# A change to a kernel

A Trainium2 kernel in raw Bass. Each change is traced through the code before it is run; then its result is given, and at the end why.

## The inputs

From the reference program:

~~~python
D_MODEL = 1024
BATCH = 1
SEQ = 512
DEPTH = 1
MIX_WIDTH = D_MODEL
HEAD_DIM = 64
ATT_WIDTH = MIX_WIDTH // 2
ATT_HEADS = ATT_WIDTH // HEAD_DIM
IDX_HEADS = 4
IDX_DIM = HEAD_DIM
TOPK_MAX = 256
Q_BLOCK = 128
ROPE_THETA = 10000.0
INDEXER_SCALE = (IDX_HEADS ** -0.5) * (IDX_DIM ** -0.5)
SSD_WIDTH = MIX_WIDTH - ATT_WIDTH
SSD_HEAD_DIM = 64
SSD_HEADS = SSD_WIDTH // SSD_HEAD_DIM
SSD_GROUPS = 2
D_STATE = 64
CONV_WIDTH = 4
CONV_CH = SSD_WIDTH + 2 * SSD_GROUPS * D_STATE
CHUNK = 128
N_GROUPS_MOE = 4
EXPERTS_PER_GROUP = 4
N_EXPERTS = N_GROUPS_MOE * EXPERTS_PER_GROUP
TOP_K_IN_GROUP = 2
EXPERT_FF = 256
ALPHA = (2 * DEPTH) ** 0.25
BETA = (8 * DEPTH) ** -0.25
LN_EPS = 1e-5
IN_SPLIT_SIZES = (ATT_WIDTH, HEAD_DIM, HEAD_DIM, IDX_HEADS * IDX_DIM, IDX_DIM, IDX_HEADS, SSD_WIDTH, CONV_CH, SSD_HEADS)
IN_WIDTH = sum(IN_SPLIT_SIZES)
IN_SPLIT_POINTS = tuple(int(v) for v in np.cumsum(IN_SPLIT_SIZES)[:-1])
BLOCK = 128
EPS = 1e-6
MLA_HEADS = 8
MLA_NOPE = 64
def setup_inputs(seed=0):
    out = dict(first_inputs(seed))
    for name, value in second_inputs(seed + 1).items():
        if name != "x":
            out[name + "_2"] = value
    return out
def setup_inputs(seed=0):
    import zlib
    import numpy as np
    out = dict(_drawn_inputs(seed))
    spreads = {}
    factors = {'conv_b': 2.947,
     'b_route_group': 4.511,
     'b_route_expert': 4.594,
     'norm_attn_2': 4.921,
     'b_gate_2': 14.94,
     'norm_ckv_2': 3.734,
     'q_norm_mla_2': 5.187,
     'k_norm_mla_2': 4.442,
     'q_norm_dil_2': 4.383,
     'k_norm_dil_2': 5.154,
     'b_router_group_2': 19.601,
     'b_router_expert_2': 30.57,
     'norm_ffn_2': 6.447}
    for name, (base, spread) in spreads.items():
        noise = np.random.default_rng([zlib.crc32(name.encode()), seed]).standard_normal(out[name].shape)
        drawn = base * np.exp(spread * noise) if base else spread * noise
        out[name] = jnp.asarray(drawn.astype(out[name].dtype))
    for name, factor in factors.items():
        out[name] = (out[name] * factor).astype(out[name].dtype)
    return out
~~~

## The kernel

This version passes the check below. Parts that the changes do not touch are left out, as marked.

~~~python
from contextlib import ExitStack, nullcontext
import numpy as np
import concourse.bass as bass
from concourse import mybir
F32 = mybir.dt.float32
BF16 = mybir.dt.bfloat16
F32R = mybir.dt.float32r
I32 = mybir.dt.int32
U32 = mybir.dt.uint32
ALU = mybir.AluOpType
ACT = mybir.ActivationFunctionType
AX = mybir.AxisListType.X
P = 128
SEQ = 512
TT = SEQ // P
DM = 1024
KD = DM // P
# ... lines 18 to 31 left out
FF = 256
E1, G1 = 16, 4
E2, G2 = 32, 4
S1, S2 = 96, 64
W_SLOTS = 4
SLOTS_2 = 7
def most_tiles(experts, slots):
    return experts + 2 * SEQ // slots
SLOTS1, SLOTS2 = S1 * most_tiles(E1, S1), S2 * most_tiles(E2, S2)
VECS = [("dt_bias", 8), ("a_log", 8), ("d_skip", 8), ("ssd_norm_w", 512), ("ln1_g", DM), ("ln1_b", DM),
        ("b1", G1 + E1), ("ln2_g", DM), ("ln2_b", DM), ("norm_attn", DM), ("norm_ckv", 256),
        ("q_norm_mla", 96), ("k_norm_mla", 96), ("q_norm_dil", 192), ("k_norm_dil", 192),
        ("b_gate", 2 * DM), ("norm_ffn", DM), ("b2", G2 + E2)]
# ... lines 45 to 112 left out
class Core:
    def __init__(self, nc, ctx, d):
        self.nc, self.ctx, self.d = nc, ctx, d
        self.uid = 0
        self.held = ExitStack()
# ... lines 118 to 120 left out
        self.chunks_loaded = 0
        self.gather_sems = [ctx.enter_context(nc.semaphore(f"gathered{i}")) for i in range(4 + 2 * TT)]
    def sem(self, name):
        self.uid += 1
        sem = self.held.enter_context(self.nc.semaphore(f"{name}_{self.uid}"))
        self.held_sems.append(sem)
        return sem
    def lasting_sem(self, name):
        return self.ctx.enter_context(self.nc.semaphore(name))
    def retire(self):
        old = self.held, self.held_sems
        self.held, self.held_sems = ExitStack(), []
        return old
    def sb(self, ctx, name, shape, dt=F32, side="left"):
        return ctx.enter_context(self.nc.sbuf_tensor(name, shape, dt, side=side))
    def ps(self, ctx, name, shape=(P, 512), dt=F32):
        return ctx.enter_context(self.nc.psum_tensor(name, list(shape), dt))
    def turned_rows(self, ctx, name):
        self.rows_held = ctx.enter_context(ExitStack())
# ... lines 140 to 143 left out
    def next_pieces(self, eng, split):
        n = self.chunks_loaded - 2
# ... lines 146 to 148 left out
    def load_chunk(self, sp, chunk):
        slot = self.chunks_loaded % 2
        kd, width = chunk.shape[1:]
        sp.dma_start(self.w[:, slot, 0:kd, 0:width], chunk).then_inc(self.w_in[slot], 16)
        self.chunks_loaded += 1
# ... lines 154 to 161 left out
    def vec(self, name):
        a, w = VEC_AT[name]
        return self.d["vecs"][:, a:a + w]
# ... lines 165 to 172 left out
def transpose_split(k, name, src, dst, blocks):
    nc = k.nc
    with ExitStack() as s:
# ... lines 176 to 200 left out
def transpose_tiles(k, name, src, dst, blocks):
    nc = k.nc
    with ExitStack() as s:
# ... lines 204 to 234 left out
def place_block1(k, ctx):
    with ExitStack() as over:
        k.sb(over, "consts_kept", [P, CONST_AT["upto"][0]])
        k.w1_over_consts = k.sb(over, "e2_w1_6a", [P, 5 * 2 * FF])
    k.consts = k.sb(k.ctx, "consts", [P, NCONST])
    k.consts_b = k.sb(k.ctx, "consts_b", [P, NCONST_B], BF16)
    k.x1 = k.sb(k.ctx, "x_res", [P, TT, DM])
    k.row_stats = k.sb(k.ctx, "row_stats", [P, TT, 2, 6])
    k.logits = k.sb(k.ctx, "logits", [P, TT, G2 + E2])
    with ExitStack() as over:
        k.w1_over_rows = [k.sb(over, f"e2_w1_{i}", [P, KD * 2 * FF]) for i in (2, 3)]
# ... lines 246 to 255 left out
def front(k, ctx):
# ... lines 257 to 271 left out
        for tt in tiles:
            ins = dve.max(best[:, tt], scores[tt][:])
        step(ins)
        for tt in tiles:
# ... lines 276 to 279 left out
    with ExitStack() as s:
# ... lines 281 to 311 left out
        with nc.Block() as block:
            @block.sync
            def _(sp):
# ... lines 315 to 320 left out
                sp.dma_start(k.ssd_vec[:, 24:536], k.vec("ssd_norm_w")).then_inc(vec_in, 16)
# ... lines 322 to 640 left out
def attention(k, name, units, out, lanes=2, stats=None, sync=None, aside=None, retired=None, shared=False, fill=0):
# ... lines 642 to 658 left out
    with ExitStack() as s:
# ... lines 660 to 688 left out
        with nc.Block() as block:
# ... lines 690 to 694 left out
            def _(pool):
# ... lines 696 to 698 left out
                if retired is not None:
                    for sem in retired[1]:
# ... lines 701 to 818 left out
    if retired is not None:
        retired[0].close()
def state_space(k, ctx):
# ... lines 822 to 826 left out
    with ExitStack() as s2:
# ... lines 828 to 958 left out
                    pool.tensor_tensor(At[:, u % 2], bc(k.c("after"), 1, 4), bc(A[:, c, 4 * g:4 * g + 4], 2, P),
                                       ALU.mult).then_inc(at_ready, 1)
# ... lines 961 to 1130 left out
def out_rows(k, name, src, xT, tmp, vecs, loads, router, lg, rows, finished, scale=None, gain_cols=None, early=None, over_rows=None):
    nc, x1 = k.nc, k.x1
    centred = gain_cols is None
    W = lg.shape[-1]
    q0, READY = k.chunks_loaded - 2, 4
    gain, shift = vecs
    with ExitStack() as s:
# ... lines 1138 to 1155 left out
        with nc.Block() as block:
            @block.sync
            def _(sp):
# ... lines 1159 to 1165 left out
                if early:
                    early(sp)
                for tt in range(TT):
# ... lines 1169 to 1172 left out
                    sp.dma_start(rows[tt * P:(tt + 1) * P, :], finished(tt)).then_inc(k.rows_stored, 16)
# ... lines 1174 to 1288 left out
            def _(dve):
# ... lines 1290 to 1307 left out
                def logits_of(tt):
                    dve.wait_ge(logits, max(TT - 1, tt + 1))
                    bank = logits_bank(tt)
                    if centred:
                        step(dve.tensor_tensor(lg[:, tt, :], bank, bv[:], ALU.add))
                    else:
                        step(dve.scalar_tensor_tensor(lg[:, tt, :], bank, m[:, 3, tt:tt + 1], bv[:], ALU.mult, ALU.add))
# ... lines 1315 to 1328 left out
                for tt in range(TT):
# ... lines 1330 to 1339 left out
                    else:
# ... lines 1341 to 1343 left out
                        dve.tensor_scalar(m[:, 1, tt:tt + 1], m[:, 0, tt:tt + 1], 1.0 / DM, EPS, ALU.mult,
# ... lines 1345 to 1371 left out
        for tt in range(TT):
# ... lines 1373 to 1377 left out
def project(k, name, lhsT, chunks, evac, ahead=0, then=(), after=None, turn=None, aside=None, aside_act=None, load=None, ready=0, prefill=False):
# ... lines 1379 to 1383 left out
    q0 = k.chunks_loaded - ahead
# ... lines 1385 to 1387 left out
    with ExitStack() as s:
# ... lines 1389 to 1481 left out
                            if b >= 2:
                                pe.wait_ge(turn_out, b - 1)
                            for tt in range(TT):
                                a = turn_src(b // 4, tt, b % 4)
                                ins = pe.transpose(tbanks[b % 2][0:a.shape[1], tt * P:(tt + 1) * P], a, k.c("ident"))
                            ins.then_inc(turned, 1)
            @block.vector
            def _(dve):
                step = Chain(dve, step_d)
                if aside:
                    aside(dve, step)
                for i in range(n):
                    for tt in range(TT):
                        if tt < TT - 1:
                            dve.wait_ge(done, i * (TT - 1) + tt + 1)
                        else:
                            dve.wait_ge(piece_done, kd * (i + 1))
                        evac(dve, step, i, tt, banks[(i * TT + tt) % NBANK]).then_inc(free, 1)
                        dve.wait_ge(free, i * TT + tt + 1)
                    if i < afters:
                        if first:
                            first(dve, step, i).then_inc(first_done, 1)
                        else:
                            dve.sem_inc(first_done, 1)
                        if last:
                            dve.wait_ge(middle_done, i + 1)
                            last(dve, step, i)
                            dve.sem_inc(finished, 1)
def expert_weights(k, name, ctx):
    w1 = [k.sb(ctx, f"{name}_w1_{i}", [P, KD * 2 * FF]) for i in range(W_SLOTS)]
    w2 = [k.sb(ctx, f"{name}_w2_{i}", [P, 2 * DM]) for i in range(W_SLOTS)]
    w1_in, w2_in = ([k.sem(f"{name}_{n}{i}") for i in range(W_SLOTS)] for n in ("w1", "w2"))
    return w1, w2, w1_in, w2_in
def first_loads(sp, weights, slots, w_gu, w_dn):
    w1, w2, w1_in, w2_in = weights
    for e in slots:
        sp.dma_start(w1[e][:], w_gu[e]).then_inc(w1_in[e], 16)
        sp.dma_start(w2[e][:], w_dn[e]).then_inc(w2_in[e], 16)
def route(k, name, E, G, S, lg, ctx, loads, retired, rows, x_in):
    nc = k.nc
    PG, NT, W = E // G, most_tiles(E, S), G + E
    J = -(-SEQ // S) - 1
    k.gate = k.sb(ctx, f"{name}_gate", [P, 2, TT])
    k.slot = k.sb(ctx, f"{name}_slot", [P, 2, TT], U32)
    GROUPS = 2 if 2 * S == P else 1
    k.tok_of = k.sb(ctx, f"{name}_tok_of", [GROUPS * S, NT], U32)
    parts = rows.rearrange("t (m f) -> (t m) f", m=GROUPS)
    k.xg = [k.sb(ctx, f"{name}_xg{i}", [GROUPS * S, DM // GROUPS]) for i in range(2)]
    k.y_of = k.sb(ctx, f"{name}_y_of", [P, NT], U32) if 2 * S == P else None
    k.exp_of = k.sb(ctx, f"{name}_exp_of", [1, NT - E], I32)
    k.used = k.sb(ctx, f"{name}_used", [1, 1], I32)
    with ExitStack() as s:
        (group_max, group_sum, group_p, first_max, second_max, gap, gap_exp, pair_sum, share, key_max) = (
            k.sb(s, f"{name}_{n}", [P, TT]) for n in ("gmax", "gsum", "gp", "max1", "max2", "gap", "gapexp", "psum",
                                                      "share", "keymax"))
        g_diff, g_exp, g_key, g_hot = (k.sb(s, f"{name}_g{i}", [P, TT, G]) for i in range(4))
        mine, key, hot1, rest, hot2 = (k.sb(s, f"{name}_e{i}", [P, TT, PG]) for i in range(5))
        wide = k.sb(s, f"{name}_wide", [P, TT, G, PG])
        OH = k.sb(s, f"{name}_oh", [P, 2, TT, G, PG])
        picked = k.sb(s, f"{name}_picked", [P, 2, TT, E])
        M, ones, before = (k.sb(s, f"{name}_{n}", shape, BF16) for n, shape in (("m", [P, TT, E]), ("ones", [P, P]),
                                                                              ("before", [P, P])))
        full = k.sb(s, f"{name}_full", [P, J])
        above = k.sb(s, f"{name}_above", [P, E, J])
        past = k.sb(s, f"{name}_past", [P, 2, TT, J])
        extra, cum, base, zero = (k.sb(s, f"{name}_{n}", [P, E]) for n in ("extra", "cum", "base", "zero"))
        cmp = k.sb(s, f"{name}_cmp", [1, NT - E, E])
        tef = k.sb(s, f"{name}_tef", [1, NT - E])
        pos, q, over, tile, own, r, slotf = (k.sb(s, f"{name}_{n}", [P, 2, TT]) for n in ("pos", "q", "over", "tile",
                                                                                         "own", "r", "slotf"))
        ohr = k.sb(s, f"{name}_ohr", [P, 2, TT, S])
        ohj = k.sb(s, f"{name}_ohj", [P, 2, TT, NT])
        empty = k.sb(s, f"{name}_empty", [P, NT])
        rbank, totals, tbank = (k.ps(s, f"{name}_{n}") for n in ("rbank", "totals", "tbank"))
        (step_d, diff_ready, exp_ready, m_ready, rank_done, oh_ready, tok_done, bits_ready, xg_ready, tok_ready) = (
            k.sem(f"{name}_{n}") for n in ("step", "diff", "exp", "mready", "rank", "oh", "tok", "bits", "xg", "tokready"))
# ... lines 1558 to 1564 stand in the diff
                for sem in retired[1]:
                    pool.sem_clear(sem)
                for x in k.xg:
                    pool.memset(x[:], 0.0).then_inc(xg_ready, 1)
                pool.wait_ge(k.rows_stored, 16 * TT)
                pool.wait_ge(xg_ready, 2)
                pool.wait_ge(tok_ready, 1)
                for b in range(2):
                    pool.indirect_dma_start(k.xg[b][:], None, parts, bass.IndirectOffsetOnAxis(
                        ap=k.tok_of[:, b:b + 1], axis=0), bounds_check=GROUPS * SEQ - 1, oob_is_err=False).then_inc(x_in[b], 16)
            @block.tensor
            def _(pe):
                pe.wait_ge(bits_ready, 3)
                pe.wait_ge(m_ready, 1)
                flat = M[:].rearrange("p t e -> p (t e)")
                for tt in range(TT):
                    pe.matmul(totals[:, 0:E], ones[:], M[:, tt, :], start=(tt == 0), stop=(tt == TT - 1))
                pe.matmul(rbank[:, 0:TT * E], before[:], flat, start=True, stop=False)
                for tt in range(1, TT):
                    ins = pe.matmul(rbank[:, tt * E:TT * E], ones[:], flat[:, 0:(TT - tt) * E], start=False, stop=(tt == TT - 1))
                ins.then_inc(rank_done, 1)
                for j in range(2 * TT):
                    i, tt = divmod(j, TT)
                    if tt == 0:
                        pe.wait_ge(oh_ready, i + 1)
                    for g in range(1 if k.y_of is None else 2):
                        ins = pe.matmul(tbank[g * S:(g + 1) * S, 0:NT], ohr[:, i, tt, :], ohj[:, i, tt, :], start=(j == 0),
                                        stop=(j == 2 * TT - 1))
                ins.then_inc(tok_done, 1)
            @block.scalar
            def _(act):
                act.activation(ones[:], k.c("ones"), ACT.Copy).then_inc(bits_ready, 1)
                act.activation(before[:], k.c("before"), ACT.Copy).then_inc(bits_ready, 1)
                act.activation(full[:], k.c("iota")[:, 1:J + 1], ACT.Copy, scale=float(S)).then_inc(bits_ready, 1)
                act.wait_ge(diff_ready, 1)
                act.activation(g_exp[:], g_diff[:], ACT.Exp).then_inc(exp_ready, 1)
                act.wait_ge(diff_ready, 2)
                act.activation(gap_exp[:], gap[:], ACT.Exp).then_inc(exp_ready, 1)
            @block.vector
            def _(dve):
                step = Chain(dve, step_d)
                def first_best(x, best, down, key, onehot, n):
                    step(dve.reduce_max(best[:], x, AX))
                    step(dve.tensor_tensor(key, x, bc(best[:], 2, n), ALU.is_equal))
                    step(dve.tensor_tensor(key, key, down, ALU.mult))
                    step(dve.reduce_max(key_max[:], key, AX))
                    step(dve.tensor_tensor(onehot, key, bc(key_max[:], 2, n), ALU.is_equal))
                def down(n):
                    return bc(k.c("down")[:, P - n:P], 1, TT)
                def choose(i, hot):
                    step(dve.tensor_tensor(OH[:, i], bc(g_hot[:], 3, PG), bc(hot[:], 2, G), ALU.mult))
                step(dve.memset(zero[:], 0.0))
                gl = lg[:, :, 0:G]
                first_best(gl, group_max, down(G), g_key[:], g_hot[:], G)
                dve.tensor_tensor(g_diff[:], gl, bc(group_max[:], 2, G), ALU.subtract).then_inc(diff_ready, 1)
                step(dve.tensor_tensor(wide[:], lg[:, :, G:W].rearrange("p t (g e) -> p t g e", g=G),
                                       bc(g_hot[:], 3, PG), ALU.mult))
                step(dve.reduce_sum(mine[:], wide[:].rearrange("p t g e -> p t e g"), AX))
                first_best(mine[:], first_max, down(PG), key[:], hot1[:], PG)
                step(dve.scalar_tensor_tensor(rest[:], hot1[:], NEG, mine[:], ALU.mult, ALU.add))
                first_best(rest[:], second_max, down(PG), key[:], hot2[:], PG)
                choose(0, hot1)
                choose(1, hot2)
                flat = OH[:].rearrange("p i t g e -> p i t (g e)")
                dve.tensor_tensor(M[:], flat[:, 0], flat[:, 1], ALU.add).then_inc(m_ready, 1)
                dve.tensor_tensor(gap[:], second_max[:], first_max[:], ALU.subtract).then_inc(diff_ready, 1)
                both, pairs = OH[:].rearrange("p i t g e -> p (i t) (g e)"), picked[:].rearrange("p i t e -> p (i t) e")
                step(dve.tensor_tensor(pairs, both, bc(k.c("iota")[:, 0:E], 1, 2 * TT), ALU.mult))
                step(dve.reduce_sum(own[:], picked[:], AX))
                dve.wait_ge(bits_ready, 3)
                dve.wait_ge(rank_done, 1)
                step(dve.tensor_tensor(above[:], bc(totals[:, 0:E], 2, J), bc(full[:], 1, E), ALU.is_gt))
                step(dve.reduce_sum(extra[:], above[:], AX))
                step(dve.tensor_tensor_scan(cum[:], extra[:], zero[:], 0.0, ALU.add, ALU.add))
                step(dve.scalar_tensor_tensor(base[:], cum[:], E - 1.0, extra[:], ALU.add, ALU.subtract))
# ... lines 1640 to 1646 left out
                step(dve.tensor_scalar(over[:], q[:], 1.0, None, ALU.min))
                step(dve.tensor_tensor(tile[:], tile[:], own[:], ALU.subtract))
                step(dve.tensor_tensor(tile[:], tile[:], over[:], ALU.mult))
# ... lines 1650 to 1682 left out
    retired[0].close()
# ... lines 1684 to 1688 left out
def experts(k, name, E, S, x_in, rows, w_gu, w_dn, out_rows, weights, late, tail):
    nc = k.nc
    NT, R = most_tiles(E, S), W_SLOTS
    w1, w2, w1_in, w2_in = weights
    with ExitStack() as s:
# ... lines 1694 to 1699 left out
        y = [k.sb(s, f"{name}_y{i}", [S, DM]) for i in range(2)]
# ... lines 1701 to 1735 left out
        with nc.Block() as block:
            @block.sync
            def _(sp):
                used = sp.value_load(k.used[0:1, 0:1], min_val=E, max_val=NT)
                def load(e, i, b):
                    t = R * i + b
                    sp.wait_ge(gu_done, t - (R - 1))
                    sp.dma_start(w1[b][:], w_gu[bass.ds(e, 1)].rearrange("a p n -> (a p) n")).then_inc(w1_in[b], 16)
                    sp.wait_ge(w2_lo, t - (R - 1))
                    sp.dma_start(w2[b][:], w_dn[bass.ds(e, 1)].rearrange("a p n -> (a p) n")).then_inc(w2_in[b], 16)
# ... lines 1746 to 1750 left out
                first_loads(sp, weights, late, w_gu, w_dn)
# ... lines 1752 to 1759 left out
            def _(pool):
                used = pool.value_load(k.used[0:1, 0:1], min_val=E, max_val=NT)
                def tile(i, b, more):
                    t = R * i + b
                    if not isinstance(t, int) or t >= 2:
# ... lines 1765 to 1768 left out
                        pool.indirect_dma_start(xg[b % 2][:], None, rows, bass.IndirectOffsetOnAxis(
# ... lines 1770 to 1776 left out
            def _(pe):
# ... lines 1778 to 1787 left out
                def half(t, b, bank, n, signal):
                    for m in range(FF // P):
                        for c in range(KD):
                            for g in range(2):
                                w = c * 2 * FF + (n + m) * P + g * HD
                                ins = pe.matmul(bank[b % 2][g * HD:(g + 1) * HD, m * S:(m + 1) * S], w1[b][:, w:w + HD],
# ... lines 1794 to 1806 left out
                def tile(i, b, more):
                    t = R * i + b
                    pe.wait_ge(w1_in[b], 16 * i + 16)
# ... lines 1810 to 1818 left out
                    half(t, b, ubank, FF // P, gu_done)
# ... lines 1820 to 1826 left out
            def _(dve):
# ... lines 1828 to 1840 left out
                def tile(i, b, more):
# ... lines 1842 to 1846 left out
                    dve.tensor_tensor(w2_part(k.xl, b, 0), w2[b][:].rearrange("p (q n) -> p q n", q=4),
# ... lines 1848 to 1865 left out
            def _(act):
# ... lines 1867 to 1872 left out
                def take_y(i, b):
# ... lines 1874 to 1880 left out
                    act.dma_start(out_rows[bass.ds(t * S, S), :], y[b % 2][:]).then_inc(y_out[b % 2], 16)
                def tile(i, b, more):
# ... lines 1883 to 1889 left out
                    act.wait_ge(w2_in[b], 16 * i + 16)
                    if not isinstance(t, int) or t >= 2:
                        act.wait_ge(y_done, t - 1)
                    act.activation(w2_part(k.xh, b, 0), w2[b][:].rearrange("p (q n) -> p q n", q=4),
# ... lines 1894 to 1908 left out
def experts_moving(k, name, E, S, x_in, rows, w_gu, w_dn, out_rows, weights, late, tail):
    nc = k.nc
    w1, w2, w1_in, w2_in = weights
    NT, R = most_tiles(E, S), len(w1)
    slot = Slots(E, NT, R, 4)
    GROUPS, SLOTS = P // S, out_rows.shape[0]
    U = GROUPS * S
    FG = FF // GROUPS
    YG = DM // GROUPS
    with ExitStack() as s:
# ... lines 1919 to 1941 left out
        def parts_of(b):
            if not isinstance(w1[b], list):
                return [(w1[b], 0)]
            return [(part, sum(x.shape[1] for x in w1[b][:i])) for i, part in enumerate(w1[b])]
# ... lines 1946 to 1949 left out
        parts = rows.rearrange("t (m f) -> (t m) f", m=GROUPS)
# ... lines 1951 to 1953 left out
        halves = out_rows.rearrange("s (m f) -> (s m) f", m=GROUPS)
        with nc.Block() as block:
            @block.sync
            def _(sp):
                used = sp.value_load(k.used[0:1, 0:1], min_val=E, max_val=NT)
                def load(e, t):
                    b, u = slot.of[t], slot.last[t]
                    sp.wait_ge(gu_done, u + 1)
                    for part, a in parts_of(b):
                        n = part.shape[1]
                        sp.dma_start(part[:], w_gu[bass.ds(e, 1), :, a:a + n].rearrange("a p n -> (a p) n")).then_inc(w1_in[b], 16)
                    sp.wait_ge(y_done, u + 1)
                    sp.dma_start(w2[b][:], w_dn[bass.ds(e, 1)].rearrange("a p n -> (a p) n")).then_inc(w2_in[b], 16)
# ... lines 1967 to 2006 left out
            def _(pe):
# ... lines 2008 to 2033 left out
                def down(t):
                    b = slot.of[t]
                    pe.wait_ge(w2_in[b], 16 * slot.turn[t] + 16)
# ... lines 2037 to 2039 left out
                    for m in range(2):
                        for c in range(2):
                            ins = pe.matmul(ybank[t % 2][m * S:(m + 1) * S, :], hT[:, c * S:(c + 1) * S],
                                            w2[b][:, c * DM + m * 512:c * DM + (m + 1) * 512], start=(c == 0), stop=(c == 1))
                    ins.then_inc(y_done, 1)
                def tile(t, more):
                    b = slot.of[t]
                    pe.wait_ge(w1_in[b], 16 * len(parts_of(b)) * (slot.turn[t] + 1))
# ... lines 2048 to 2116 left out
class Combine:
    def __init__(self, k, name, out_rows, room, x, out):
        self.k, self.out_rows, self.x, self.out = k, out_rows, x, out
        self.rows = [room[j // 4][:, j % 4 * DM:(j % 4 + 1) * DM] for j in range(2 * TT)]
# ... lines 2121 to 2125 left out
    def gather(self, pool):
        pool.wait_ge(self.stored, 1)
        for j in range(2 * TT):
            tt, i = divmod(j, 2)
            pool.indirect_dma_start(self.rows[j], None, self.out_rows, bass.IndirectOffsetOnAxis(
                ap=self.k.slot[:, i, tt:tt + 1], axis=0)).then_inc(self.row_in[j], 16)
    def add(self, dve):
        x = self.x
        for tt in range(TT):
            for i in range(2):
                j = 2 * tt + i
                dve.wait_ge(self.row_in[j], self.row_base[j] + 16)
                dve.scalar_tensor_tensor(x[:, tt, :], self.rows[j], self.k.gate[:, i, tt:tt + 1], x[:, tt, :],
# ... lines 2139 to 2141 left out
        for tt in range(TT):
# ... lines 2143 to 2145 left out
class CombineAndNorm:
    def __init__(self, k, name, out_rows, room, scale, vecs, then):
        self.k, self.out_rows, self.scale, self.then = k, out_rows, scale, then
        self.rows = [room[j // 4][:, j % 4 * DM:(j % 4 + 1) * DM] for j in range(2 * TT)]
# ... lines 2150 to 2158 left out
    def load(self, sp):
        for i, n in enumerate(("ln2_g", "ln2_b")):
            sp.dma_start(self.vecs[:, i, :], self.k.vec(n)).then_inc(self.vec_in, 16)
# ... lines 2162 to 2168 left out
    def gather(self, pool):
        pool.wait_ge(self.stored, 1)
        for j in range(2 * TT):
            tt, i = divmod(j, 2)
            pool.indirect_dma_start(self.rows[j], None, self.out_rows, bass.IndirectOffsetOnAxis(
                ap=self.k.slot[:, i, tt:tt + 1], axis=0)).then_inc(self.row_in[j], 16)
    def scale_rows(self, act):
        for tt in range(TT):
            act.activation(self.k.x1[:, tt, :], self.k.x1[:, tt, :], ACT.Copy, scale=self.scale).then_inc(self.scaled, 1)
    def turn(self, pe, banks, idle):
        for tt in range(TT):
# ... lines 2180 to 2184 left out
            for b in range(KD):
                ins = pe.transpose(banks[tt % 2][b // 4][:, b % 4 * P:(b % 4 + 1) * P],
                                   self.rows[2 * tt + 1][:, b * P:(b + 1) * P], self.k.c("ident"))
# ... lines 2188 to 2192 left out
    def roots(self, act, banks):
# ... lines 2194 to 2197 left out
        def square(tt):
            act.wait_ge(self.x_done, tt + 1)
            act.activation(self.rows[2 * tt], self.k.x1[:, tt, :], ACT.Square, accum_out=m[:, 3, tt:tt + 1]).then_inc(
                self.squared, 1)
        def scaled_row(tt):
# ... lines 2203 to 2205 left out
            act.activation(self.rows[2 * tt + 1], self.k.x1[:, tt, :], ACT.Copy, scale=m[:, 6, tt:tt + 1]).then_inc(
# ... lines 2207 to 2216 left out
        for tt in range(1, TT):
# ... lines 2218 to 2223 left out
    def add(self, dve, banks):
        k, m = self.k, self.m
        step, x = Chain(dve, self.step_d), k.x1
        def mean_square(tt):
            dve.wait_ge(self.squared, tt + 1)
            dve.tensor_scalar(m[:, 4, tt:tt + 1], m[:, 3, tt:tt + 1], 1.0 / DM, EPS, ALU.mult, ALU.add).then_inc(
# ... lines 2230 to 2240 left out
        for tt in range(TT):
            dve.wait_ge(self.scaled, tt + 1)
            for i in range(2):
                j = 2 * tt + i
                dve.wait_ge(self.row_in[j], self.row_base[j] + 16)
                dve.scalar_tensor_tensor(x[:, tt, :], self.rows[j], k.gate[:, i, tt:tt + 1], x[:, tt, :],
# ... lines 2247 to 2254 left out
            step(dve.scalar_tensor_tensor(self.rows[2 * tt], x[:, tt, :], self.mv[:, tt, 0:1], self.vecs[:, 0, :],
# ... lines 2256 to 2260 left out
            dve.scalar_tensor_tensor(x[:, tt, :], self.rows[2 * tt], m[:, 2, tt:tt + 1], self.vecs[:, 1, :],
# ... lines 2262 to 2279 left out
def angles(k, dve, step, pi32, pos, work, cos, sin):
# ... lines 2281 to 2284 left out
    ang, turns, over = work
# ... lines 2286 to 2292 left out
    step(dve.tensor_scalar(over[:], cos[:], float(np.pi), -2 * float(np.pi), ALU.is_gt, ALU.mult))
    step(dve.tensor_tensor(cos[:], cos[:], over[:], ALU.add))
    step(dve.tensor_scalar(cos[:], cos[:], EDGE, -EDGE, ALU.min, ALU.max))
    return dve.tensor_scalar(sin[:], sin[:], EDGE, -EDGE, ALU.min, ALU.max)
def latent_projections(k, v, qT, kT):
# ... lines 2298 to 2303 left out
    first_chunk = k.chunks_loaded - 2
    wh, wl = k.w_ring
    with ExitStack() as s:
# ... lines 2307 to 2343 left out
        with nc.Block() as block:
            @block.sync
            def _(sp):
                sp.dma_start(pi32[:], d["positions"]).then_inc(vec_in, 16)
                sp.dma_start(ckv_gain[:], k.vec("norm_ckv")).then_inc(vec_in, 16)
# ... lines 2349 to 2422 left out
            def _(pool):
# ... lines 2424 to 2434 left out
                C, S = bc(cos[:, 3], 1, 4), bc(sin[:, 3], 1, 4)
# ... lines 2436 to 2619 left out
def latent_attention(k):
    nc, d = k.nc, k.d
    with ExitStack() as s:
# ... lines 2623 to 2627 left out
        for tt in order:
# ... lines 2629 to 2633 left out
        retired = k.retire()
        attention(k, "mlaatt", units, lambda g: k.o_mla[:, order[g], :].rearrange("p (h d) -> p h d", h=8), lanes=1,
                  retired=retired, fill=4)
DIL_ORDER = (1, 2, 0)
FOLD = 4
# ... lines 2639 to 2642 left out
def dilated_attention(k, ctx):
    nc, d = k.nc, k.d
    NG, NU = len(DIL), TT * 8
    with ExitStack() as s:
# ... lines 2647 to 2661 left out
        for turn, g in enumerate(DIL_ORDER):
            fold = DIL[g][1] > 1
            with ExitStack() as s1:
# ... lines 2665 to 2673 left out
                project(k, f"dil{g}", lhs, dil_chunks(d, turn), lambda *a: take(*a, turn, nat), ahead=2,
                        load=None if turn else load_gains, ready=4, then=dil_chunks(d, turn + 1)[0:2], after=head_rms(k, s1, f"dilnorm{g}", 2, head),
                        turn=(2, lambda i, tt, b: nat[:, i, tt, b * P:(b + 1) * P], lambda i, b: qkT[:, 4 * i + b, :]))
                units = []
                for tt in range(TT):
                    lo = tt if fold else max(0, tt - 1)
                    for h in range(8):
                        r = slice(HD * (h % 2), HD * (h % 2) + HD)
                        if fold:
                            masks = [(slope4[:, h, :], dfold[:, g - 1, :], 0, P)]
                        else:
                            masks = [(slope[:, h, :], dlo[:, 2 * P - (tt + 1 - lo) * P:], 0, (tt + 1 - lo) * P)]
                        units.append(dict(q=qkT[r, h // 2, tt * P:(tt + 1) * P],
                                          keys=qkT[r, 4 + h // 2, lo * P:(tt + 1) * P], masks=masks,
                                          values=[nat[:, 2, b, h * HD:(h + 1) * HD] for b in range(lo, tt + 1)]))
                def store(sp, out_free, g=g):
                    rows = d["folded"][g - 1].rearrange("(l j) n -> l j n", j=FOLD)
                    for j in range(TT):
                        sp.wait_ge(out_free, j + 1)
                        sp.dma_start(rows[:, j, :], o_raw[:, g, j, :]).then_inc(folded_out, 16)
                def load_back(sp, out_free):
                    sp.wait_ge(folded_out, 2 * TT * 16)
                    for f in (1, 2):
                        sp.dma_start(o_raw[:, f], d["folded"][f - 1].rearrange("(t p) n -> p t n", p=P)).then_inc(
                            folded_in, 16)
                retired = None if turn == 1 else k.retire()
                attention(k, f"dilatt{g}", units, lambda t: o_raw[:, g, t, 0:512].rearrange("p (h d) -> p h d", h=8),
                          stats=[lambda j, count=1, a=a: o_raw[:, g, j // 8, a + j % 8:a + j % 8 + 2 * count - 1:2]
                                 for a in (512, 520)],
                          sync=store if fold else load_back, retired=retired, fill=4)
def merged_branches(k, ctx):
    nc = k.nc
    NG = len(DIL)
    o_raw = k.o_raw
    nmax, den = (o_raw[:, :, :, a:a + 8] for a in (512, 520))
    diff, e, part = (k.sb(ctx, f"merge_{n}", [P, NG, TT, 8]) for n in ("diff", "e", "part"))
    least, total, inv = (k.sb(ctx, f"merge_{n}", [P, TT, 8]) for n in ("least", "total", "inv"))
    tmp = k.sb(ctx, "merge_tmp", [P, 512])
    diff_ready, e_ready = k.sem("merge_diff"), k.sem("merge_e")
    def weights(act):
        act.wait_ge(diff_ready, 1)
        act.activation(e[:], diff[:], ACT.Exp).then_inc(e_ready, 1)
    def merge(dve, step):
        dve.wait_ge(k.folded_in, 2 * 16)
        step(dve.tensor_tensor(least[:], nmax[:, 0], nmax[:, 1], ALU.min))
        step(dve.tensor_tensor(least[:], least[:], nmax[:, 2], ALU.min))
        for g in range(NG):
            ins = dve.tensor_tensor(diff[:, g], least[:], nmax[:, g], ALU.subtract)
            if g < NG - 1:
                step(ins)
        ins.then_inc(diff_ready, 1)
        dve.wait_ge(e_ready, 1)
        for g in range(NG):
            step(dve.tensor_tensor(part[:, g], e[:, g], den[:, g], ALU.mult))
        step(dve.reduce_sum(total[:], part[:].rearrange("p g t h -> p t h g"), AX))
        step(dve.reciprocal(inv[:], total[:]))
        for g in range(NG):
            step(dve.tensor_tensor(e[:, g], e[:, g], inv[:], ALU.mult))
        for tt in range(TT):
            o = k.o_dil[:, tt, :].rearrange("p (h d) -> p h d", h=8)
            t3 = tmp[:].rearrange("p (h d) -> p h d", h=8)
            for g in range(NG):
                w = bc(e[:, g, tt, :], 2, HD)
                x = o_raw[:, g, tt, 0:512].rearrange("p (h d) -> p h d", h=8)
                step(dve.tensor_tensor(t3 if g else o, x, w, ALU.mult))
                if g:
                    step(dve.tensor_tensor(o, o, t3, ALU.add))
    return merge, weights
def second_block(k):
    nc, d = k.nc, k.d
    stage, last = ExitStack(), k.ctx.enter_context(ExitStack())
    k.sb(stage, "block2_w_room", [P, 2, KD, 512])
    k.sb(stage, "block2_ring_room", [P, 2, 4, 512])
    with ExitStack() as s:
        branches, folds = ExitStack(), ExitStack()
# ... lines 2749 to 2754 stand in the diff
            bg_in = k.sem("gate_bias_in")
            def load_bias(sp):
                sp.dma_start(bg[:], k.vec("b_gate")).then_inc(bg_in, 16)
            def half(i):
                return gates[:, i // 2, :, i % 2 * 512:(i % 2 + 1) * 512]
            def add_bias(dve, step, i, tt, bank):
                if (i, tt) == (0, 0):
                    dve.wait_ge(bg_in, 16)
                return dve.tensor_tensor(half(i)[:, tt], bank[:], bg[:, i * 512:(i + 1) * 512], ALU.add)
            def sigmoid(act, i):
                return act.activation(half(i), half(i), ACT.Sigmoid)
            merge, weights = merged_branches(k, s1)
            project(k, "gates", k.xs_lhs, columns(d["w_gates"], 512), add_bias, ahead=2,
                    then=columns(d["w_o_mla"], 512), after=(4, None, sigmoid, None), aside=merge, aside_act=weights, load=load_bias,
                    ready=4, prefill=True)
        folds.close()
        turned = ExitStack()
        oT = [k.sb(turned, f"oT_{x}", [P, 8, SEQ], F32R) for x in ("hi", "lo")]
        transpose_split(k, "oT", lambda tt, b: (k.o_mla if b < 4 else k.o_dil)[:, tt, (b % 4) * P:(b % 4 + 1) * P],
                        lambda b: tuple(x[:, b, :] for x in oT), 8)
        follow = [columns(d["w_o_dil"], 512), columns(d["w_out2"], 512)]
        def gated(dve, step, j, tt, bank, i):
            x, y = (gates[:, n, tt, j * 512:(j + 1) * 512] for n in (i, 0))
# ... lines 2778 to 2784 stand in the diff
                    lambda dve, step, j, tt, bank: gated(dve, step, j, tt, bank, i), ahead=2, then=follow[i],
                    ready=4, prefill=True)
        turned.close()
        branches.close()
        lg = k.logits
        early = [[k.sb(last, f"e2_{n}_{i}", [P, size], side="right") for i in range(2)]
                 for n, size in (("w1", KD * 2 * FF), ("w2", 2 * DM))]
        gain_cols = k.sb(s, "ffn_gain_t", [P, KD])
        k.rows_stored = k.lasting_sem("r2_rows_stored")
        w1_in, w2_in = ([k.lasting_sem(f"e2_{n}{i}") for i in range(SLOTS_2)] for n in ("w1", "w2"))
        spare = k.w[:, 1 - (k.chunks_loaded - 2) % 2].rearrange("p c n -> p (c n)")
        gain = spare[:, 0:DM]
# ... lines 2797 to 2808 stand in the diff
    stage.close()
    k.rows_held.close()
# ... lines 2811 to 2828 stand in the diff
        w1.append([k.w1_over_consts, k.sb(s, "e2_w1_6b", [P, 3 * 2 * FF])])
        experts_moving(k, "e2", E2, S2, k.gather_sems[2:4], d["rows"], d["gu2"], d["dn2"], slots, weights, late,
                       Combine(k, "c2", slots, w1[2:4], k.x1, d["out"]))
def first_block(k):
    nc, d = k.nc, k.d
    with ExitStack() as s:
        place_block1(k, s)
        k.weight_buffers(s, "block1")
        front(k, s)
        state_space(k, s)
        att = k.sb(s, "att1", [P, TT, 512])
        units, retired = [], k.retire()
        bias_step, bias_ready = k.sem("bias_step"), k.sem("bias_ready")
        order = (2, 1, 0, 3)
        for tt in order:
            w = (tt + 1) * P
            for h in range(H1):
                r = slice(HD * (h % 2), HD * (h % 2) + HD)
                units.append(dict(q=k.ropeT[r, h // 2, tt * P:w], keys=k.ropeT[r, 4, 0:w],
                                  masks=[(k.cb("ident_b"), k.key_bias[:, tt, 0:w], 0, w)],
                                  values=[k.v[:, b, 0:HD] for b in range(tt + 1)]))
        units[(TT - 1) * H1]["wait"] = (bias_ready, 1)
        def best_of_last(dve, st):
            n = st - (st + 1) // 4
            if st % 4 == 3 or n >= k.best_rounds:
                return
            k.best_round(dve, Chain(dve, bias_step, 2 * n))
            if n == k.best_rounds - 1:
                k.last_biases(dve).then_inc(bias_ready, 1)
        blank_out, x_nat_in = k.sem("blank_out"), k.sem("x_nat_in")
        def load_beside(sp, out_free):
            for chunk in columns(d["w_out"], 512):
                k.load_chunk(sp, chunk)
            sp.dma_start(k.x1[:], d["x_nat"]).then_inc(x_nat_in, 16)
            sp.wait_ge(x_nat_in, 16)
            first = min(E1 * S1, E2 * S2)
            spare = d["slots"][first:, :].rearrange("(n p) (a f) -> n p a f", p=P, f=256)
            for i in range(spare.shape[0]):
                sp.dma_start(spare[i], bc(k.blank[:], 1, DM // 256)).then_inc(blank_out, 16)
            sp.wait_ge(blank_out, 16 * spare.shape[0])
        attention(k, "dsa", units, lambda g: att[:, order[g], :].rearrange("p (h d) -> p h d", h=8),
                  sync=load_beside, aside=best_of_last, retired=retired, shared=True)
        cat = lambda tt, b: att[:, tt, b * P:(b + 1) * P] if b < 4 else k.y[:, tt, (b - 4) * P:(b - 3) * P]
        lg = k.logits[:, :, 0:G1 + E1]
        k.rows_stored = k.lasting_sem("r1_rows_stored")
        free = k.xbcT[:].rearrange("p c n -> p (c n)")
        gain, shift = free[:, 0:DM], free[:, DM:2 * DM]
        out_rows(k, "out1", cat, k.w[:, (k.chunks_loaded - 2) % 2], k.sz[:].rearrange("p (a t) n -> p a (t n)", a=2),
                 (gain, shift), [(gain, k.vec("ln1_g")), (shift, k.vec("ln1_b"))], (d["w_route1"], k.vec("b1")), lg,
                 d["rows"], lambda tt: k.x1[:, tt, :], scale=ALPHA)
    s, retired = ExitStack(), k.retire()
    with ExitStack() as early:
        k.weight_buffers(early, "block2")
# ... lines 2882 to 2888 stand in the diff
                                                  mla_chunks(d)[0:2]))
def program(nc, d):
    with ExitStack() as ctx:
        k = Core(nc, ctx, d)
        first_block(k)
        second_block(k)
def lay_out(a):
    f = np.float32
    A = {n: np.asarray(v) for n, v in a.items()}
    L = {n: (v[0] if v.ndim > 1 else v) for n, v in A.items() if n not in ("x", "positions_2")}
    o = {}
    x = A["x"][0]
    o["x_nat"] = x.reshape(TT, P, DM).transpose(1, 0, 2)
    o["xT"] = x.T.reshape(KD, P, SEQ).transpose(1, 0, 2)
    w = L["w_in"]
    rows = lambda m: m.reshape(-1, P, m.shape[1]).transpose(1, 0, 2)
    q, kk, vv, iq, ik, iw, z, xbc, dt = np.split(w, np.cumsum([512, 64, 64, 256, 64, 4, 512, 768]), axis=1)
    spare = np.zeros((DM, P - FEW), f)
    cols = np.concatenate([q, kk, kk, iq, ik, ik, xbc, vv, iw, dt, spare], axis=1)
    o["w_in_t"] = cols.reshape(KD, P, -1, P).transpose(2, 1, 0, 3).reshape(-1, P, KD * P)
    o["w_z"] = rows(z)
    cw = np.concatenate([L["conv_w"], L["conv_b"][None]], 0)
    o["convw"] = cw.reshape(5, 6, P).transpose(2, 1, 0)
    o["w_out"] = rows(L["w_out"])
    o["w_route1"] = rows(np.concatenate([L["w_route_group"], L["w_route_expert"]], 1))
    def expert(wg, wu, wd, groups=1):
        E = wg.shape[0]
        parts = [m.reshape(E, DM, groups, 1, FF // groups) for m in (wg, wu)]
        gu = np.concatenate(parts, 3).reshape(E, KD, P, 2 * FF).transpose(0, 2, 1, 3).reshape(E, P, -1)
        return gu, wd.reshape(E, 2, P, DM).transpose(0, 2, 1, 3).reshape(E, P, -1)
    o["gu1"], o["dn1"] = expert(L["w_gate"], L["w_up"], L["w_down"])
    o["gu2"], o["dn2"] = expert(L["w_gate_2"], L["w_up_2"], L["w_down_2"], P // S2)
    v = {"b1": np.concatenate([L["b_route_group"], L["b_route_expert"]]),
         "b2": np.concatenate([L["b_router_group_2"], L["b_router_expert_2"]])}
    for n, width in VECS:
        if n not in v:
            v[n] = L[n] if n in L else L[n + "_2"]
    flat = np.concatenate([np.asarray(v[n]).reshape(-1) for n, _ in VECS])
    o["vecs"] = np.broadcast_to(flat[None], (P, NVEC))
    w2 = L["w_in_2"]
    o["w_mla"] = rows(w2[:, 0:MLA_COLS])
    o["w_dil"] = rows(w2[:, MLA_COLS:MLA_COLS + 9 * 512])
    o["w_gates"] = rows(w2[:, MLA_COLS + 9 * 512:])
    o["w_ukv"] = rows(L["w_ukv_2"])
    o["w_o_mla"], o["w_o_dil"], o["w_out2"] = rows(L["w_o_mla_2"]), rows(L["w_o_dil_2"]), rows(L["w_out_2"])
    o["w_route2"] = rows(np.concatenate([L["w_router_group_2"], L["w_router_expert_2"]], 1))
    o["attn_gain_t"] = L["norm_attn_2"].reshape(KD, P).T
    o["ffn_gain_t"] = L["norm_ffn_2"].reshape(KD, P).T
    o["positions"] = A["positions_2"][0].reshape(TT, P).T.astype(np.int32)
    o["consts"], o["consts_b"] = constants()
    return {n: np.ascontiguousarray(m) for n, m in o.items()}
def kernel(**inputs):
    import concourse.bacc as bacc
    from concourse.bass_utils import run_bass_kernel_spmd
    nc = bacc.Bacc("TRN2", target_bir_lowering=False, num_devices=1)
    arrays = {f"in_{n}": m for n, m in lay_out(inputs).items()}
    d = {n[3:]: nc.dram_tensor(n, m.shape, mybir.dt.from_np(m.dtype), kind="ExternalInput").ap()
         for n, m in arrays.items()}
    d["consts_b"] = d["consts_b"].bitcast(BF16)
    d["rows"] = nc.dram_tensor("token_rows", (SEQ, DM), F32, kind="Internal").ap()
    d["slots"] = nc.dram_tensor("slot_rows", (max(SLOTS1, SLOTS2), DM), F32, kind="Internal").ap()
    d["folded"] = nc.dram_tensor("folded_rows", (2, SEQ, 528), F32, kind="Internal").ap()
    d["out"] = nc.dram_tensor("out", (SEQ, DM), F32, kind="ExternalOutput").ap()
    program(nc, d)
    r = run_bass_kernel_spmd(nc, [arrays], core_ids=[0])
    return r.results[0]["out"].reshape(1, SEQ, DM)
~~~

## The check

Each version is built for the chip and then run in the instruction-level simulator with its race detector on. The run must end, and the outputs must be finite and agree with the reference within bounds. A version can fail by a data race, a semaphore race, a deadlock, NaN or inf, wrong values, a read of memory that it has not written, or a refusal by the build. The simulator fills memory that was never written with NaN and refuses most reads of bytes that still belong to an earlier tile.

## Change 1, to the kernel above

~~~diff
--- before.py
+++ after.py
@@ -1558,7 +1558,6 @@
         with nc.Block() as block:
             @block.sync
             def _(sp):
-                sp.wait_ge(k.rows_stored, 16 * TT)
                 loads(sp)
             @block.gpsimd
             def _(pool):
@@ -2749,6 +2748,8 @@
         k.o_mla, k.o_dil = (k.sb(branches, n, [P, TT, 512], side="right") for n in ("o_mla", "o_dil"))
         latent_attention(k)
         dilated_attention(k, folds)
+        with ExitStack() as over:
+            w1_over_gates = k.sb(over, "e2_w1_4", [P, KD * 2 * FF])
         gates = k.sb(s, "gates", [P, 2, TT, DM])
         with ExitStack() as s1:
             bg = k.sb(s1, "gate_bias", [P, 2 * DM])
@@ -2778,7 +2779,7 @@
             ins = dve.tensor_tensor(x, x, bank[:], ALU.mult)
             if i:
                 step(ins)
-                ins = dve.tensor_tensor(y, y, x, ALU.add)
+                ins = dve.tensor_tensor(x, x, y, ALU.add)
             return ins
         for i, n in enumerate(("w_o_mla", "w_o_dil")):
             project(k, n, lambda tt, c: tuple(x[:, 4 * i + c, tt * P:(tt + 1) * P] for x in oT), columns(d[n], 512),
@@ -2797,12 +2798,13 @@
         def load_early(sp):
             first_loads(sp, early + [w1_in, w2_in], range(2), d["gu2"], d["dn2"])
             sp.dma_start(k.w1_over_consts[:], d["gu2"][6][:, 0:5 * 2 * FF]).then_inc(w1_in[6], 16)
+            sp.dma_start(w1_over_gates[:], d["gu2"][4]).then_inc(w1_in[4], 16)
         def load_over_rows(sp):
             for e in (2, 3):
                 sp.dma_start(k.w1_over_rows[e - 2][:], d["gu2"][e]).then_inc(w1_in[e], 16)
-        out_rows(k, "out2", lambda tt, b: gates[:, 0, tt, b * P:(b + 1) * P], k.w[:, (k.chunks_loaded - 2) % 2],
+        out_rows(k, "out2", lambda tt, b: gates[:, 1, tt, b * P:(b + 1) * P], k.w[:, (k.chunks_loaded - 2) % 2],
                  spare[:, DM:2 * DM].unsqueeze(1), (gain, None), [(gain, k.vec("norm_ffn"))],
-                 (d["w_route2"], k.vec("b2")), lg, d["rows"], lambda tt: gates[:, 0, tt, :],
+                 (d["w_route2"], k.vec("b2")), lg, d["rows"], lambda tt: gates[:, 1, tt, :],
                  gain_cols=(gain_cols[:], d["ffn_gain_t"]),
                  early=load_early,
                  over_rows=load_over_rows)
@@ -2811,18 +2813,22 @@
     with ExitStack() as s:
         for i in (2, 3):
             k.sb(s, f"e2_w1_room_{i}", [P, KD * 2 * FF])
-        w1 = early[0] + k.w1_over_rows + [k.sb(s, f"e2_w1_{i}", [P, KD * 2 * FF]) for i in range(4, SLOTS_2 - 1)]
-        w2 = early[1] + [k.sb(s, f"e2_w2_{i}", [P, 2 * DM]) for i in range(2, SLOTS_2)]
+        with ExitStack() as over:
+            k.sb(over, "block2_room", [P, 2 * KD * 512 + 2 * 4 * 512])
+            k.sb(over, "e2_w1_room_4", [P, KD * 2 * FF])
+            w2_5, w2_6, w2_2, w2_3 = (k.sb(over, f"e2_w2_{i}", [P, 2 * DM]) for i in (5, 6, 2, 3))
+        w1 = early[0] + k.w1_over_rows + [w1_over_gates, k.sb(s, "e2_w1_5", [P, KD * 2 * FF])]
+        w2 = early[1] + [w2_2, w2_3, k.sb(s, "e2_w2_4", [P, 2 * DM]), w2_5, w2_6]
         weights = w1, w2, w1_in, w2_in
         def rest_of_loads(sp):
-            for e in (2, 3):
+            for e in (2, 3, 4):
                 sp.dma_start(w2[e][:], d["dn2"][e]).then_inc(w2_in[e], 16)
-            first_loads(sp, weights, range(4, 5), d["gu2"], d["dn2"])
             sp.dma_start(w1[5][:], d["gu2"][5]).then_inc(w1_in[5], 16)
+            sp.wait_ge(k.rows_stored, 16 * TT)
+            for e in (5, 6):
+                sp.dma_start(w2[e][:], d["dn2"][e]).then_inc(w2_in[e], 16)
         def late(sp):
-            sp.dma_start(w2[5][:], d["dn2"][5]).then_inc(w2_in[5], 16)
             sp.dma_start(w1[6][1][:], d["gu2"][6][:, 5 * 2 * FF:]).then_inc(w1_in[6], 16)
-            sp.dma_start(w2[6][:], d["dn2"][6]).then_inc(w2_in[6], 16)
         slots = d["slots"][0:SLOTS2, :]
         route(k, "r2", E2, G2, S2, lg, s, rest_of_loads,
               k.retire(), d["rows"], k.gather_sems[2:4])
@@ -2882,7 +2888,10 @@
     weights = expert_weights(k, "e1", s)
     with s:
         vecs = (k.sb(s, "ln2_vecs", [P, 2, DM]), k.sb(s, "attn_gain_t", [P, KD]), k.sb(s, "ln2_mv", [P, TT, 2]), k.sb(s, "ln2_m", [P, 7, TT]))
-        route(k, "r1", E1, G1, S1, lg, s, lambda sp: first_loads(sp, weights, range(2), d["gu1"], d["dn1"]), retired,
+        def first_two_loads(sp):
+            sp.wait_ge(k.rows_stored, 16 * TT)
+            first_loads(sp, weights, range(2), d["gu1"], d["dn1"])
+        route(k, "r1", E1, G1, S1, lg, s, first_two_loads, retired,
               d["rows"], k.gather_sems[0:2])
         experts(k, "e1", E1, S1, k.gather_sems[0:2], d["rows"], d["gu1"], d["dn1"], d["slots"][0:SLOTS1, :], weights,
                 range(2, W_SLOTS), CombineAndNorm(k, "c1", d["slots"][0:SLOTS1, :], weights[0][2:4], ALPHA, vecs,
~~~

### Trace

1. The diff, in order.
 - `route`: SP loses `sp.wait_ge(k.rows_stored, 16 * TT)` ahead of `loads(sp)`.
 - `second_block`: `w1_over_gates` ("e2_w1_4") is allocated and closed just before `gates`.
 - `gated`: the sum goes into `x` (`gates[:, 1]`) instead of `y` (`gates[:, 0]`).
 - `load_early`: adds a DMA of `gu2[4]` into `w1_over_gates`, raising `w1_in[4]`.
 - `out_rows`: the source and `finished` move to `gates[:, 1]`.
 - Route stage: a closed stack `over` places `w2_5, w2_6, w2_2, w2_3`; lists `w1` and `w2` are rebuilt; `rest_of_loads` and `late` are reshuffled.
 - `r1`: `first_two_loads` carries the removed wait.

2. The removed wait, block 1. `first_two_loads` begins with `sp.wait_ge(k.rows_stored, 16 * TT)` = 64 and then `first_loads`, so r1 issues the same SP sequence as before. Pool keeps its own `pool.wait_ge(k.rows_stored, 16 * TT)` ahead of its gathers from `rows`. Nothing changes there.

3. Address of `w1_over_gates`. Its size is KD*2*FF = 4096 floats = 16384 B. `gates` is 2*4*1024 floats = 32768 B and is allocated directly after `over` closes, so both start at one address and the tile covers exactly `gates[:, 0]`. `gates[:, 1]` is the next 16384 B. The printed lines 2749 to 2754 hold nothing between the two.

4. `gated`. For i=0, x and y are both `gates[:, 0]`, and x becomes x*bank. For i=1, `gates[:, 1]` is multiplied by the bank, `step(ins)` waits, and then `tensor_tensor(x, x, y, ALU.add)` writes `gates[:, 1]`. The operands are SBUF, in place element for element, and the sum is commutative. `gates[:, 1]` held the second gate, from `half(2)` and `half(3)`, and has no later reader as a gate. The transposes and the row stores both now name index 1, so the values agree.

5. Is `gates[:, 0]` dead when `early(sp)` writes it? Its last reader is the DVE add of project "w_o_dil". That add carries `.then_inc(free, 1)`, followed by `dve.wait_ge(free, i * TT + tt + 1)`; the last trip is i=1, tt=3, value 8. DVE therefore leaves that block only after the add has completed, and SP writes in a later block. `out_rows` receives only `gates[:, 1]` views. The Trainium skill's Vector page warns that a same-engine read after a write needs a semaphore; the `step` before the add supplies it.

6. Placement in the route stage, in bytes past the end of `logits`.
 - `e2_w1_room_2` and `_3`: 0 to 32768, over the turned rows. Their allocation is in left-out lines; two [P, 8, 512] halves would give 32768.
 - `block2_room`: 8192+4096 floats = 49152 B, 32768 to 81920, equal to the `stage` rooms.
 - `e2_w1_room_4`: 81920 to 98304, equal to `gates[:, 0]`.
 - `w2_5`, `w2_6`: 98304 to 114688, equal to `gates[:, 1]`.
 - `w2_2`, `w2_3`: 114688 to 131072, past `gates`.
 This requires `folds` not to sit on the left under `gates`. `folds.close()` comes while `gates` is still held, and `o_mla` and `o_dil` use the right side, which fits `folds` being on the right.

7. Does the route scratch run into these tiles, now that `over` is closed? After the rooms come `e2_w1_5` (16384) and `e2_w2_4` (8192), up to 57344. With NT = 48, J = 7, E = 32, the kept tiles are gate 32, slot 32, tok_of 192, xg 4096, y_of 192, exp_of 64, used 32: 4640 with padding to 32. Scratch: ten small 320, g 256, e 640, wide 512, OH 1024, picked 1024, M/ones/before 768, full 32, above 896, past 224, four of 128 = 512, cmp 2048, tef 64, seven of 32 = 224, ohr 2048, ohj 1536, empty 192: 12320. The end is 57344+16960 = 74304, below 81920, so 7616 B of clearance remain above the scratch.

8. The expert stage. After route, the pointer is 61984; `e2_w1_6b` adds 3*512*4 = 6144, reaching 68128. The scratch of `experts_moving` has 13792 B before tile 4. Its allocations are left out. Two transposed inputs and two outputs of 2048 B, with a few 512 B hidden tiles, would come to about 11 KiB. No printed line shows an overlap.

9. SP in r2 without the wait in front. First come `w2[2]`, `w2[3]`, `w2[4]` and `w1[5]`. The DMAs possibly still in flight are the row stores, whose source is `finished(tt)` = `gates[:, 1]`, at 98304 to 114688. The targets are 114688 to 131072, 49152 to 57344 and 32768 to 49152: all disjoint. Those bytes held `gain_cols`, `out_rows` scratch and `k.w`, whose engine readers belong to the block that has ended. Next comes `sp.wait_ge(k.rows_stored, 64)` and only then `w2[5]` and `w2[6]` over `gates[:, 1]`. The Trainium skill's DMA page says the same queue is not a substitute for waiting on the first DMA's completion semaphore, and that the full increment shows the data has landed; 4 stores of 16 make 64, the full count.

10. Could Pool's early `memset` of `k.xg`, which precedes its wait, strike a row store? `xg` lies near 57600 to 61696 and the stores read from 98304 up, so the two do not meet.

11. Semaphore counts. `w1_in[4]`: 16 from `load_early`, one part, expected 16*1. `w1_in[5]`: 16. `w1_in[6]`: 16 early and 16 in `late`, with two parts, expected 32. `w2_in[0..1]` come from `first_loads`, `[2..4]` and `[5..6]` from `rest_of_loads`: 16 each, once. `late` no longer raises `w2_in[5]` or `[6]`, so nothing counts twice. The sems are lasting, so Pool's clearing of retired ones does not reach them. List order: `w1` has indices 0 to 5 and then the appended 6; `w2` has 0,1,2,3,4,5,6. Both match `SLOTS_2` = 7.

12. Does `Combine` touch an overlaid tile? Its room is `w1[2:4]`, the tiles over the old rows, which did not move.

13. Names and space. "e2_w1_4" now appears once beside "e2_w1_room_4", and every "e2_w2_i" once. In the route stage the top past `logits` is 131072, plus 49152 on the right, 16384 for `x1` and 768 for stats and logits: 197376. `NCONST` and other lasting tiles are left out, so the total cannot be formed. The expert stage before the change already reached 117280 plus its scratch, so growth is a few KiB at most.

14. Weighing. No fault is certain or shown. The riskiest new access is the load of `w2[5]` and `w2[6]` over `gates[:, 1]` while row stores read it; `sp.wait_ge(k.rows_stored, 16 * TT)` directly before closes it. The early load over `gates[:, 0]` is closed by the `free` wait. What stays open is unseen scratch and the SBUF total. A pass is expected.

Verdict before the run: it passes the check (chance of passing: 79 in 100).

### Result

The version passed the check. It also gave the right result on a Trainium2 chip.

## Why change 1 passed

A near version read memory that it had not written, or went out of bounds:

~~~text
RuntimeError: Attempt to read data for sbuf tensor gates (id: 210) accessed memory that's potentially conflicting with
  - r2_xg1 (line 135, 
~~~

From that version to this one:

~~~diff
--- before.py
+++ after.py
@@ -2814,9 +2814,10 @@
         for i in (2, 3):
             k.sb(s, f"e2_w1_room_{i}", [P, KD * 2 * FF])
-        w1_5 = k.sb(s, "e2_w1_5", [P, KD * 2 * FF])
-        w2_4, w2_5, w2_2, w2_3 = (k.sb(s, f"e2_w2_{i}", [P, 2 * DM]) for i in (4, 5, 2, 3))
-        k.sb(s, "e2_w1_room_4", [P, KD * 2 * FF])
-        w1 = early[0] + k.w1_over_rows + [w1_over_gates, w1_5]
-        w2 = early[1] + [w2_2, w2_3, w2_4, w2_5, k.sb(s, "e2_w2_6", [P, 2 * DM])]
+        with ExitStack() as over:
+            k.sb(over, "block2_room", [P, 2 * KD * 512 + 2 * 4 * 512])
+            k.sb(over, "e2_w1_room_4", [P, KD * 2 * FF])
+            w2_5, w2_6, w2_2, w2_3 = (k.sb(over, f"e2_w2_{i}", [P, 2 * DM]) for i in (5, 6, 2, 3))
+        w1 = early[0] + k.w1_over_rows + [w1_over_gates, k.sb(s, "e2_w1_5", [P, KD * 2 * FF])]
+        w2 = early[1] + [w2_2, w2_3, k.sb(s, "e2_w2_4", [P, 2 * DM]), w2_5, w2_6]
         weights = w1, w2, w1_in, w2_in
         def rest_of_loads(sp):
@@ -2824,7 +2825,7 @@
                 sp.dma_start(w2[e][:], d["dn2"][e]).then_inc(w2_in[e], 16)
             sp.dma_start(w1[5][:], d["gu2"][5]).then_inc(w1_in[5], 16)
-            sp.dma_start(w2[5][:], d["dn2"][5]).then_inc(w2_in[5], 16)
             sp.wait_ge(k.rows_stored, 16 * TT)
-            sp.dma_start(w2[6][:], d["dn2"][6]).then_inc(w2_in[6], 16)
+            for e in (5, 6):
+                sp.dma_start(w2[e][:], d["dn2"][e]).then_inc(w2_in[e], 16)
         def late(sp):
             sp.dma_start(w1[6][1][:], d["gu2"][6][:, 5 * 2 * FF:]).then_inc(w1_in[6], 16)
~~~

The easiest place to break is `gates[:, 1]`: `out_rows` stores it to `rows` through `lambda tt: gates[:, 1, tt, :]`, and the next block starts while those stores may still read it. The removed wait in front of `loads(sp)` had held back only SP's loads, not Pool.

The near version placed `w1_5`, four `w2` tiles, `e2_w1_room_4` and one more `w2` tile on `s`, which stays open, so everything `route` allocates came after them. The message names a read of `gates` conflicting with `r2_xg1`. Pool's `pool.memset(x[:], 0.0)` on `k.xg` stands before `pool.wait_ge(k.rows_stored, 16 * TT)`, so nothing ordered it after the stores. The reader is likely one of those row stores; the cut message does not name it.

In this version `block2_room`, the room for tile 4 and the tiles over and past `gates[:, 1]` sit in `over`, which closes. Past the rooms of tiles 2 and 3, only `e2_w1_5` and `e2_w2_4` stay below `route`'s tiles, so by the printed sizes and the placement of step 6 `r2_xg1` ends about 20 KB below `gates`. The two tiles that do lie on `gates[:, 1]`, `w2_5` and `w2_6`, load after `sp.wait_ge(k.rows_stored, 16 * TT)`.

The rule comes from the message and the code; the DMA page adds that only the full completion count shows that a DMA is done.

The trace in hindsight. The forecast was right. Step 10 decided it, asking whether the early `memset` of `k.xg` meets a row store; steps 6 and 7 gave the addresses and step 9 the wait for `w2[5]` and `w2[6]`.

Recounted: 57344 + 4640 + 12320 = 74304, leaving 7616 to 81920; 57344 + 4640 = 61984, and 6144 more is 68128, leaving 13792; four stores of 16 make 64.

Step 6 rested on left-out lines for the turned rows and `folds`, step 8 on a guess of "about 11 KiB" for the expert scratch, and step 13 left the SBUF total open. Step 9 is incomplete where it gives the row stores as the DMAs in flight: no printed line waits for the loads of `load_early` and `load_over_rows` before `route`, though by the same addresses they miss its targets. The pass settles that the build found room and that the simulator saw no conflict there.

To carry over. When a wait on DMA stores is moved later in one queue, find every other engine's writes that precede its own wait, such as a `memset` of gather buffers, and check by address that none lies on the stores' source.
